# A change to a kernel

A Trainium2 kernel in Tile. Each change is traced through the code before it is run; then its result is given, and at the end why.

## The inputs

From the reference program:

~~~python
D_MODEL = 1024
BATCH = 1
SEQ = 1024
DEPTH = 1
N_SB_HEADS = 8
SB_HEAD_DIM = 64
SB_WIDTH = N_SB_HEADS * SB_HEAD_DIM
POOL_WINDOWS = (2, 4, 8, 16)
N_POOL_GROUPS = len(POOL_WINDOWS)
POOL_GROUP_DIM = 128
POOL_WIDTH = N_POOL_GROUPS * POOL_GROUP_DIM
MIX_WIDTH = SB_WIDTH + POOL_WIDTH
IN_PROJ_WIDTH = 3 * SB_WIDTH + POOL_WIDTH
Q_BLOCK = 128
N_EXPERT_GROUPS = 4
EXPERTS_PER_GROUP = 4
N_EXPERTS = N_EXPERT_GROUPS * EXPERTS_PER_GROUP
TOP_K_IN_GROUP = 2
EXPERT_HIDDEN = 512
DEEPNORM_ALPHA = (2.0 * DEPTH) ** 0.25
DEEPNORM_BETA = (8.0 * DEPTH) ** -0.25
LN_EPS = 1e-5
N_MOD = 6
kernel_name = "hybrid_stickbreak_pool_hmoe_deepnorm_adaln"
_drawn_inputs = setup_inputs
def setup_inputs(seed: int = 0) -> dict:
    key = jax.random.key(seed)
    ks = jax.random.split(key, 20)
    f32 = jnp.float32
    n = lambda k, shape, s: jax.random.normal(k, shape, f32) * s
    d = D_MODEL
    w_in = n(ks[4], (DEPTH, d, IN_PROJ_WIDTH), d ** -0.5)
    v_cols = jnp.zeros((IN_PROJ_WIDTH,), f32).at[2 * SB_WIDTH:3 * SB_WIDTH].set(1.0)
    w_in = w_in * (1.0 + (DEEPNORM_BETA - 1.0) * v_cols)
    return {
        "x": n(ks[0], (BATCH, SEQ, d), 1.0),
        "c": n(ks[1], (BATCH, d), 1.0),
        "w_ada": n(ks[2], (DEPTH, d, N_MOD * d), 0.1 * d ** -0.5),
        "b_ada": n(ks[3], (DEPTH, N_MOD * d), 0.01),
        "w_in": w_in,
        "w_pool": n(ks[5], (DEPTH, N_POOL_GROUPS, POOL_GROUP_DIM, POOL_GROUP_DIM), POOL_GROUP_DIM ** -0.5),
        "pool_scale": 1.0 + n(ks[6], (DEPTH, POOL_WIDTH), 0.05),
        "w_out": n(ks[7], (DEPTH, MIX_WIDTH, d), DEEPNORM_BETA * MIX_WIDTH ** -0.5),
        "ln1_g": 1.0 + n(ks[8], (DEPTH, d), 0.02),
        "ln1_b": n(ks[9], (DEPTH, d), 0.02),
        "w_router_group": n(ks[10], (DEPTH, d, N_EXPERT_GROUPS), d ** -0.5),
        "b_router_group": n(ks[11], (DEPTH, N_EXPERT_GROUPS), 0.01),
        "w_router_expert": n(ks[12], (DEPTH, d, N_EXPERTS), d ** -0.5),
        "b_router_expert": n(ks[13], (DEPTH, N_EXPERTS), 0.01),
        "w_gate": n(ks[14], (DEPTH, N_EXPERTS, d, EXPERT_HIDDEN), d ** -0.5),
        "w_up": n(ks[15], (DEPTH, N_EXPERTS, d, EXPERT_HIDDEN), DEEPNORM_BETA * d ** -0.5),
        "w_down": n(ks[16], (DEPTH, N_EXPERTS, EXPERT_HIDDEN, d), DEEPNORM_BETA * EXPERT_HIDDEN ** -0.5),
        "ln2_g": 1.0 + n(ks[17], (DEPTH, d), 0.02),
        "ln2_b": n(ks[18], (DEPTH, d), 0.02),
    }
def setup_inputs(seed=0):
    import zlib
    import numpy as np
    out = dict(_drawn_inputs(seed))
    spreads = {}
    factors = {'b_ada': 6.167,
     'pool_scale': 3.402,
     'ln1_g': 24.574,
     'ln1_b': 23.372,
     'b_router_group': 200.0,
     'b_router_expert': 200.0,
     'ln2_g': 23.757,
     'ln2_b': 23.998,
     'w_router_expert': 19.226,
     'w_router_group': 6.523,
     'w_gate': 5.814,
     'w_up': 5.431,
     'w_down': 5.434}
    for name, (base, spread) in spreads.items():
        noise = np.random.default_rng([zlib.crc32(name.encode()), seed]).standard_normal(out[name].shape)
        drawn = base * np.exp(spread * noise) if base else spread * noise
        out[name] = __import__('jax').numpy.asarray(drawn.astype(out[name].dtype))
    for name, factor in factors.items():
        out[name] = (out[name] * factor).astype(out[name].dtype)
    return out
~~~

## The kernel

This version passes the check below. Parts that the changes do not touch are left out, as marked.

~~~python
from contextlib import ExitStack
import numpy as np
import concourse.bass as bass
import concourse.tile as tile
from concourse import mybir
from concourse._compat import with_exitstack
F32 = mybir.dt.float32
F32R = mybir.dt.float32r
BF16 = mybir.dt.bfloat16
I32 = mybir.dt.int32
AF = mybir.ActivationFunctionType
OP = mybir.AluOpType
PSUM = bass.MemoryType.PSUM
DRAM = bass.MemoryType.DRAM
P = 128
S = 1024
D = 1024
NT = S // P
KC = D // P
HD = 64
HB = 64
PICK = (mybir.EngineType.Pool, lambda nc: nc.gpsimd)
HALF = (slice(0, HD), slice(HD, P))
TG = 2
NPAIR = 4
ALPHA = 2.0 ** 0.25
EPS = 1e-5
NE = 16
NCH = 24
GRP = 4
NG = NCH // GRP
NOTOK = 4096
NS = 2
ND = NE - NS
L2 = 1
L4 = 2
NB = 2
PY = 1
PT = 0.0
NFILL = 47
NSB = NFILL - 2
XN = "dppdpapp"
ADS = 1
XD = ()
SGD = 0
SGA = 1
WS = "vvvv"
PRE = 0
SPLIT = 800
NSP = 5
RB = 0
TB = 1
MT = 2
MP_ = 6
TURNS = (0, 13, 1, 12, 2, 11, 3, 10, 4, 9, 5, 8, 6, 7)
LS = 800
# ... lines 57 to 60 left out
BATCH = ((1, 0), (3, 2), (5, 4), (6, 6), (7, 7))
ADA = (0, 2, 4, 6, 8, 11, 14, 17, 20)
AB = 6
WB = 3
XA0 = 4
WO = (0, 3, 6, 8)
WOP = (1, 3, 5, 7)
WL = (0, 0)
ULV = ()
XL = ((), (), (4,), (5,), (6,), (), (7,), ())
ADA2 = 4
FILL = (3, "q1", "k1", 2, "q2", "k2", 1, "q3", 0, "k3")
FS = 720
FACT = (1, 3, 4, 5, 6, 7)
FL = 2
UP = tuple(range(8))
DN = tuple(range(7, -1, -1))
ORDERS = (UP, UP, DN, DN)
WINDOWS = (2, 4, 8, 16)
def row_bcast(ap, n, off=0):
    return bass.AP(tensor=ap.tensor, offset=ap.offset + off, ap=[[0, P], [1, n]])
@with_exitstack
def hybrid_layer(ctx: ExitStack, tc: tile.TileContext, x, c, w_ada, b_ada, w_qk, w_v, w_p, w_pool,
                 pool_scale, w_out, ln1_g, ln1_b, w_r, b_r, w_moe, ln2_g, ln2_b, eye, out):
    nc = tc.nc
    consts = ctx.enter_context(tc.tile_pool(name="consts", bufs=1))
    dram = ctx.enter_context(tc.tile_pool(name="dram", bufs=1, space=DRAM))
    pss = ExitStack()
    ps = pss.enter_context(tc.tile_pool(name="ps", bufs=2, space=PSUM))
    ybuf = dram.tile([S, D], F32, name="ybuf")
    u2d = dram.tile([S, D], F32, name="u2d")
    table = dram.tile([P * P, 2], F32, name="table")
    modrow = dram.tile([32, P], F32, name="modrow")
    nc.scalar.preload_act_table_set("sigmoid_and_others")
    diff = consts.tile([P, P], I32, name="diff")
    nc.gpsimd.iota(diff, pattern=[[1, P]], base=0, channel_multiplier=-1)
    ident = consts.tile([P, P], F32, name="ident")
    nc.sync.dma_start(ident, eye)
    tri = consts.tile([P, P], BF16, name="tri")
    nc.vector.tensor_scalar(tri, diff, 0.0, None, op0=OP.is_gt)
    mlim = consts.tile([P, P], F32, name="mlim")
    nc.vector.tensor_scalar(mlim, tri, -0.5, 3.0e38, op0=OP.add, op1=OP.mult)
    zcol = consts.tile([P, 1], F32, name="zcol")
    nc.gpsimd.memset(zcol, 0.0)
    cnt_i = consts.tile([P, 16], I32, name="cnt_i")
    nc.gpsimd.iota(cnt_i, pattern=[[-1, 16]], base=16, channel_multiplier=0)
    rcnt = consts.tile([P, 16], F32, name="rcnt")
    nc.vector.tensor_copy(rcnt, cnt_i)
    nc.vector.reciprocal(rcnt, rcnt)
    sg = consts.tile([P, D], F32, name="sg")
    nhalf = consts.tile([P, 1], F32, name="nhalf")
    nc.gpsimd.memset(nhalf, -0.5)
    mod = consts.tile([P, 48], F32, name="mod")
    bada = consts.tile([P, 48], F32, name="bada")
    nc.sync.dma_start(bada, b_ada)
    pscale = consts.tile([P, 4], F32, name="pscale")
    nc.sync.dma_start(pscale, pool_scale)
    def after(a, b, c=mybir.DependencyClass.NoSync):
        tc.add_manual_dep(b.ins, a.ins.name, mybir.DependencyInfo(c, mybir.DependencyReason.DATA), reason="order")
    def layer_norm_stats(src, st):
        bn = st.tile([P, 2, 6], F32, name="bn")
        for h in range(2):
            nc.vector.bn_stats(bn[:, h], src[:, h * 512:(h + 1) * 512])
        mv = st.tile([P, 2], F32, name="mv")
        nc.vector.bn_aggr(mv, bn.rearrange("p a b -> p (a b)"))
        rs = st.tile([P, 1], F32, name="rs")
        nc.vector.tensor_scalar(rs, mv[:, 1:2], EPS, None, op0=OP.add)
        nc.gpsimd.tensor_tensor(rs, rs, nhalf, op=OP.pow)
        return mv[:, 0:1], rs
    low, attn, ph = ExitStack(), ExitStack(), ExitStack()
    hold = ctx.enter_context(tc.tile_pool(name="hold", bufs=1))
    arena = hold.tile([P, 4, D], F32, name="arena")
    mixT = hold.tile([P, KC, S], F32, name="mixT")
    if True:
        up = ph.enter_context(tc.tile_pool(name="up", side="right", bufs=1))
        uh = up.tile([P, KC, S], F32R, name="uh")
        ul = up.tile([P, KC, S], F32R, name="ul")
        wi = ph.enter_context(tc.tile_pool(name="wi", side="right", bufs=2))
        sgl = [None]
        def load_w(src, raw=None, m="av"):
            raw_first = raw is not None
            if raw is None:
                raw = wi.tile([P, KC, P], F32, name="wraw", bufs=1)
            nc.sync.dma_start(raw, src)
            h = wi.tile([P, KC, P], F32R, name="wh")
# ... lines 146 to 153 left out
            l = wi.tile([P, KC, P], F32R, name="wl")
            (nc.vector if m[1] == "v" else nc.gpsimd).tensor_sub(l, raw, h)
            return h, l
        def evac_q(q):
            return lambda p, cs: nc.scalar.activation(q[:, cs], p, AF.Copy, scale=HD ** -0.5)
        def evac_k(*kk):
            def f(p, cs):
                for k, h, l in zip(kk, HALF, HALF[::-1]):
                    nc.scalar.activation(k[h, cs], p[h], AF.Copy)
                    nc.vector.tensor_sub(k[l, cs], p[h], k[h, cs])
            return f
        Q, K = {}, {}
        def new_q(cpair):
            qk = qk1 if cpair % 2 else qk0
            Q[cpair] = qk.tile([P, S], F32, name="q")
            return evac_q(Q[cpair])
        def new_k(cpair):
            qk = qk1 if cpair % 2 else qk0
            K[cpair] = (qk.tile([P, S], F32R, name="ka"), qk.tile([P, S], F32R, name="kb"))
            return evac_k(*K[cpair])
        def ada(d, wt):
            nc.sync.dma_start(wt, w_ada[d])
            nc.vector.tensor_tensor_reduce(wt, wt, sg, 1.0, bada[:, d:d + 1], op0=OP.mult, op1=OP.add,
                                           accum_out=mod[:, d:d + 1])
        with ExitStack() as p1:
            wvp = p1.enter_context(tc.tile_pool(name="wvp", side="right", bufs=1))
            wvl = wvp.tile([P, KC, 512], F32R, name="wvl")
            wvh = wvp.tile([P, KC, 512], F32R, name="wvh")
            def v_mm(pv, i, k):
                ts = slice(i * P, (i + 1) * P)
                nc.tensor.matmul(pv, uh[:, k, ts], wvh[:, k], start=k == 0, stop=False)
                nc.tensor.matmul(pv, uh[:, k, ts], wvl[:, k], start=False, stop=False)
                nc.tensor.matmul(pv, ul[:, k, ts], wvh[:, k], start=False, stop=k == KC - 1)
            def half_mm(k, n, zqk, pv):
                cs = slice(n * 512, (n + 1) * 512)
                for (h, l), o in ((wq, zqk[:, :512]), (wk, zqk[:, 512:])):
                    nc.tensor.matmul(o, h[:, k], uh[:, k, cs], start=k == 0, stop=False)
                    nc.tensor.matmul(o, h[:, k], ul[:, k, cs], start=False, stop=False)
                    nc.tensor.matmul(o, l[:, k], uh[:, k, cs], start=False, stop=k == KC - 1)
                for i in range(4):
                    v_mm(pv[i], 4 * n + i, k)
            def modulate(k, n):
                cs = slice(n * 512, (n + 1) * 512)
                s1, h1 = mod[:, 8 + k:9 + k], mod[:, k:k + 1]
                nc.scalar.activation(uh[:, k, cs], xT[:, k, cs], AF.Identity, bias=h1, scale=s1)
                nc.vector.tensor_scalar(xT[:, k, cs], xT[:, k, cs], s1, h1, op0=OP.mult, op1=OP.add)
                (nc.vector if (k, n) in ULV else nc.gpsimd).tensor_sub(ul[:, k, cs], xT[:, k, cs], uh[:, k, cs])
            def accumulators():
                zqk, zv = ps.tile([P, 1024], F32, name="zz"), ps.tile([P, 1024], F32, name="zz")
                return zqk, [ps.tile([P, 512], F32, name="mm") for _ in range(2)] + [zv[:, :512], zv[:, 512:]]
            xT = mixT
            with ExitStack() as p0:
                adap = p0.enter_context(tc.tile_pool(name="adap", bufs=AB))
                st = p0.enter_context(tc.tile_pool(name="st", bufs=3))
                cc = st.tile([P, KC], F32, name="cc", bufs=1)
                nc.sync.dma_start(cc, c)
                sc = st.tile([P, KC], F32, name="sc", bufs=1)
                nc.scalar.activation(sc, cc, AF.Sigmoid)
                nc.vector.tensor_mul(sc, sc, cc)
                cb = adap.tile([P, KC, P], F32, name="wada")
                nc.vector.tensor_copy(cb, sc[:, :, None].to_broadcast([P, KC, P]))
                pz = ps.tile([P, 1024], F32, name="zz")
                for k in range(KC):
# ... lines 217 to 221 left out
                def x_tile(i):
                    xt = arena[:, i] if i < 4 else adap.tile([P, D], F32, name="wada")
                    nc.sync.dma_start(xt, x[i * P:(i + 1) * P])
                    mean, rs = layer_norm_stats(xt, st)
                    nb = st.tile([P, 1], F32, name="nb")
                    if XN[i] != "a":
                        nc.vector.tensor_scalar(nb, mean, -1.0, None, op0=OP.mult)
                        eng = nc.gpsimd if XN[i] == "p" else nc.vector
                        eng.tensor_scalar(xt, xt, nb, rs, op0=OP.add, op1=OP.mult)
                    else:
                        nc.vector.tensor_scalar(nb, mean, rs, -1.0, op0=OP.mult, op1=OP.mult)
                        nc.scalar.activation(xt, xt, AF.Identity, bias=nb, scale=rs)
                    for g in range(2):
                        pt = ps.tile([P, 4, P], F32, name="tr")
# ... lines 236 to 247 left out
                def load_qk(r):
                    ww[r] = load_w(w_qk[r], adap.tile([P, KC, P], F32, name="wada"), WS[2 * r:2 * r + 2])
# ... lines 250 to 255 left out
                for k in range(KC):
                    wvr = adap.tile([P, 512], F32, name="wvr", bufs=WB)
# ... lines 258 to 260 left out
                    ada(8 + k, arena[:, k % 4] if k >= 4 else adap.tile([P, D], F32, name="wada"))
                    ada(k, adap.tile([P, D], F32, name="wada"))
# ... lines 263 to 274 left out
            V = ctx.enter_context(tc.tile_pool(name="vp", bufs=1)).tile([P, NPAIR, NT, P], F32, name="V")
            qk0 = low.enter_context(tc.tile_pool(name="qk0", bufs=1))
            qe, ke = new_q(0), new_k(0)
            def evacuate(n, zqk, pv):
                cs = slice(n * 512, (n + 1) * 512)
                qe(zqk[:, :512], cs)
                ke(zqk[:, 512:], cs)
                for i in range(4):
                    nc.scalar.activation(V[:, :, 4 * n + i], pv[i].rearrange("p (c t) -> p c t", c=NPAIR), AF.Copy)
            def load_f(f):
                return load_w(w_p[f] if isinstance(f, int) else w_qk[2 * int(f[1]) + (f[0] == "k")])
# ... lines 286 to 294 left out
        qk1 = low.enter_context(tc.tile_pool(name="qk1", bufs=1))
        ap = attn.enter_context(tc.tile_pool(name="ap", bufs=4))
        qsp = attn.enter_context(tc.tile_pool(name="qsp", bufs=1))
        pps = ExitStack()
        pp = pps.enter_context(tc.tile_pool(name="pp", bufs=1))
        npool = pps.enter_context(tc.tile_pool(name="npool", bufs=NB))
        QS = []
        for r in range(2):
            q = qsp.tile([P, 4, P], F32R, name=f"qs{r}")
            nc.vector.tensor_copy(q, zcol[:, :, None].to_broadcast([P, 4, P]))
            QS.append(q)
        def s0(cp, i):
            ts = slice(i * P, (i + 1) * P)
            qs = QS[(cp * NT + i) % 2]
            q = Q[cp]
            for hd, r in enumerate(HALF):
                nc.scalar.activation(qs[r, 2 * hd], q[r, ts], AF.Copy)
                nc.vector.tensor_sub(qs[r, 2 * hd + 1], q[r, ts], qs[r, 2 * hd])
                nc.vector.tensor_copy(qs[HALF[1 - hd], 2 * hd], q[r, ts])
        ST = {}
        def s1(cp, i, hd):
# ... lines 316 to 319 left out
            zz = ps.tile([P, 1024], F32, name="zz")[:, a:a + nk]
# ... lines 321 to 327 left out
            if t < NSB:
                E, N = arena[:, t % 4], npool.tile([P, S], F32, name="N")
            else:
                E, N = zz, arena[:, t % 4]
                nc.gpsimd.memset(N[:, 0:1], 0.0)
            ST[cp, i, hd] = (zz, E, N)
        def s1b(cp, i, hd):
            nk = S - i * P
            zz, E, N = ST[cp, i, hd]
            nc.vector.tensor_tensor(zz[:, :P], zz[:, :P], mlim, op=OP.min)
            nc.scalar.activation(N[:, 1:nk], zz[:, :nk - 1], AF.Sigmoid, scale=-1.0)
            nc.scalar.activation(E[:, :nk], zz, AF.Sigmoid)
        def s2(cp, i, hd):
            nk = S - i * P
            zz, E, N = ST[cp, i, hd]
            nc.vector.tensor_tensor_scan(N[:, 1:nk], N[:, 1:nk], zcol.to_broadcast([P, nk - 1]), 1.0, op0=OP.mult,
                                         op1=OP.add)
        def s3(cp, i, hd):
            nk = S - i * P
            zz, E, N = ST[cp, i, hd]
            if E is zz:
                nc.vector.tensor_mul(N[:, 1:nk], E[:, 1:nk], N[:, 1:nk])
                ST[cp, i, hd] = (zz, N, N)
                return
            cut = max(1, int(nk * PT))
            if cut > 1:
                nc.gpsimd.tensor_mul(E[:, 1:cut], E[:, 1:cut], N[:, 1:cut])
            nc.vector.tensor_mul(E[:, cut:nk], E[:, cut:nk], N[:, cut:nk])
        evn = [0]
        def s4(cp, i, hd):
# ... lines 358 to 360 left out
            for g in range(0, nb, 4):
                n = min(4, nb - g)
                AT = ap.tile([P, 4, P], F32, name="AT", bufs=4)
                ATs.append(AT)
                pt = ps.tile([P, 4, P], F32, name="tr")
# ... lines 366 to 375 left out
            po = ps.tile([P, 512], F32, name="mm")
# ... lines 377 to 382 left out
        def pool_group(g, wf):
            w = WINDOWS[g]
            pT = pp.tile([P, S], F32, name="pT")
            wpl = pp.tile([P, P], F32, name="wpl")
            nc.sync.dma_start(wpl, w_pool[:, g])
            yield from proj_steps(wf, lambda p, cs: nc.scalar.activation(pT[:, cs], p, AF.Copy))
            side.append(pool_tail(g, pT, wpl))
        def pool_tail(g, pT, wpl):
# ... lines 391 to 411 left out
            for n in range(2):
                cs = slice(n * 512, (n + 1) * 512)
                pm = ps.tile([P, 512], F32, name="mm")
# ... lines 415 to 417 left out
        def proj_steps(wf, evac):
            h, l = wf
            for n in range(2):
                cs = slice(n * 512, (n + 1) * 512)
                po = ps.tile([P, 512], F32, name="mm")
                for k in range(KC):
                    nc.tensor.matmul(po, h[:, k], uh[:, k, cs], start=k == 0, stop=False)
                    nc.tensor.matmul(po, h[:, k], ul[:, k, cs], start=False, stop=False)
                    nc.tensor.matmul(po, l[:, k], uh[:, k, cs], start=False, stop=k == KC - 1)
                    if k == KC - 1:
                        evac(po, cs)
                    yield 3
        def fillers():
            seq = FILL
            wn = w_first
            for n, f in enumerate(seq):
                wf = wn
                if n + 1 < len(seq):
                    wn = load_f(seq[n + 1])
                if isinstance(f, int):
                    yield from pool_group(f, wf)
                else:
                    cp = int(f[1])
                    yield from proj_steps(wf, new_k(cp) if f[0] == "k" else new_q(cp))
# ... lines 442 to 482 left out
        pt = ps.tile([P, 512], F32, name="tr")
        nc.tensor.transpose(pt[:32, :P], mod[:, 16:48], ident)
        rowsb = consts.tile([P, P], F32, name="rowsb")
# ... lines 486 to 490 left out
    XG = [vrow[3], vrow[1], vrow[0]]
    G1R, SH2R, S2R, G2R = (row_bcast(modrow[:], D, r * D) for r in range(4))
    p3s = ExitStack()
    p3 = p3s.enter_context(tc.tile_pool(name="p3", side="right", bufs=1))
    wos = ExitStack()
    wo = wos.enter_context(tc.tile_pool(name="wo", side="right", bufs=1))
    woh = wo.tile([P, KC, D], F32R, name="woh")
    wol = wo.tile([P, KC, D], F32R, name="wol")
    rows = wo.tile([P, 5, D], F32, name="rows")
    g1, b1, sc2, h2, gate1 = (rows[:, r] for r in range(5))
    def load_wout(ks):
        for k in ks:
            wt = (vrow[0], vrow[1], sg)[k % 3]
            nc.sync.dma_start(wt, w_out[:, k])
            nc.scalar.activation(woh[:, k], wt, AF.Copy)
            (nc.gpsimd if k in WOP else nc.vector).tensor_sub(wol[:, k], wt, woh[:, k])
# ... lines 507 to 513 left out
    wr = rt.tile([P, KC, 32], F32, name="wr")
    T = rt.tile([P, P, 2], F32, name="T")
# ... lines 516 to 519 left out
    sel = rt.tile([P, 20], F32, name="sel")
    nc.vector.tensor_scalar(sel, sel_i, 0.0, None, op0=OP.is_equal)
    nc.sync.dma_start(wr, w_r)
    br = rt.tile([P, 20], F32, name="br")
    nc.sync.dma_start(br, row_bcast(b_r, 20))
    ones = rt.tile([P, P], BF16, name="ones")
    nc.vector.memset(ones, 1.0)
    w4i = rt.tile([P, 4], I32, name="w4i")
    nc.gpsimd.iota(w4i, pattern=[[-1, 4]], base=4, channel_multiplier=0)
    w4 = rt.tile([P, 4], F32, name="w4")
    nc.vector.tensor_copy(w4, w4i)
    L = rt.tile([P, NT, 20], F32, name="L")
    row_i = diff
    nc.gpsimd.iota(row_i, pattern=[[1, P]], base=0, channel_multiplier=0)
    turn_of = rt.tile([1, ND], F32, name="turn_of")
    for p, r in enumerate(TURNS):
        nc.gpsimd.memset(turn_of[:, p:p + 1], float(r))
    eidx = rt.tile([P, 16], F32, name="eidx")
    nc.vector.tensor_copy(eidx, row_i[:, :16])
    tok = rt.tile([P, 2], F32, name="tok")
    tok_i = rt.tile([P, 2], I32, name="tok_i")
# ... lines 541 to 543 left out
    pay = rt.tile([P, NT, 2, 2], F32, name="pay")
    for n, i in enumerate(ORDERS[3]):
        nc.gpsimd.iota(pay.bitcast(I32)[:, n, :, 0], pattern=[[0, 2]], base=i * P, channel_multiplier=1)
    slot = rt.tile([P, NT, 2], I32, name="slot")
    mcum = rt.tile([P, NT + 1, 16], BF16, name="mcum")
# ... lines 549 to 555 left out
    XR = [vrow[0], vrow[1], Q[2]]
    MH = [p3.tile([P, KC, P], F32R, name="mh"), K[2][0].rearrange("p (k t) -> p k t", k=KC)]
    ML = [p3.tile([P, KC, P], F32R, name="ml"), K[2][1].rearrange("p (k t) -> p k t", k=KC)]
    AX = sg
    order = ORDERS[3]
    def inv_std(var, scale):
        nc.vector.tensor_scalar(var, var, scale, EPS, op0=OP.mult, op1=OP.add)
        nc.gpsimd.tensor_tensor(var, var, nhalf, op=OP.pow)
    def square_sum(xt, nm):
        sq = p3.tile([P, 1], F32, name="sq", bufs=2)
        junk = p3.tile([P, D], BF16, name="junk")
        nc.scalar.activation(junk, xt, AF.Square, bias=nm, accum_out=sq)
        inv_std(sq, 1.0 / D)
        return sq
    def bn_sum(xt):
        bn = p3.tile([P, 2, 6], F32, name="bn")
        for h in range(2):
            nc.vector.bn_stats(bn[:, h], xt[:, h * 512:(h + 1) * 512])
        mv = p3.tile([P, 2], F32, name="mv", bufs=2)
        nc.vector.bn_aggr(mv, bn.rearrange("p a b -> p (a b)"))
        nc.vector.tensor_scalar(mv[:, 0:1], mv[:, 0:1], -1.0, None, op0=OP.mult)
        inv_std(mv[:, 1:2], 1.0)
        return mv[:, 0:1], mv[:, 1:2]
    def affine(xt, nm, rs, g, b, cut, order=lambda *a: None):
        v, p = slice(0, cut), slice(cut, D)
        order("d", nc.vector.scalar_tensor_tensor(xt[:, v], xt[:, v], nm, g[:, v], op0=OP.add, op1=OP.mult))
        nc.vector.scalar_tensor_tensor(xt[:, v], xt[:, v], rs, b[:, v], op0=OP.mult, op1=OP.add)
        order("p", nc.gpsimd.tensor_scalar(xt[:, p], xt[:, p], nm, rs, op0=OP.add, op1=OP.mult))
        nc.gpsimd.tensor_mul(xt[:, p], xt[:, p], g[:, p])
        nc.gpsimd.tensor_add(xt[:, p], xt[:, p], b[:, p])
    def wout_pre(n):
        ts = slice(order[n] * P, (order[n] + 1) * P)
        nc.sync.dma_start(XR[n % 3], x[ts])
        for ks in (slice(0, 3), slice(4, 8)):
            split_mix(n, ks)
    def split_mix(n, ks):
        ts = slice(order[n] * P, (order[n] + 1) * P)
        mh = MH[n % 2]
        nc.scalar.activation(mh[:, ks], mixT[:, ks, ts], AF.Copy)
        nc.vector.tensor_sub(ML[n % 2][:, ks], mixT[:, ks, ts], mh[:, ks])
    def wout_mm(n):
# ... lines 597 to 604 left out
        hs = p3.tile([P, 2], F32, name="hs", bufs=2)
        ks = (0, 1, 2, 4, 5, 6, 7, 3)
        for h in range(2):
            cs = slice(h * 512, (h + 1) * 512)
            pm = ps.tile([P, 512], F32, name="mm")
# ... lines 610 to 622 left out
        else:
            nm = p3.tile([P, 1], F32, name="nm", bufs=2)
# ... lines 625 to 627 left out
        sx = p3.tile([P, 1], F32, name="sx", bufs=2)
# ... lines 629 to 632 left out
        else:
            nm = p3.tile([P, 1], F32, name="nm", bufs=2)
# ... lines 635 to 639 left out
    def wout_tail(n):
# ... lines 641 to 643 left out
        for g in range(2):
            if n >= NT - 2:
                pt = ps.tile([P, KC, P], F32, name="zz")[:, :4]
            else:
                pt = ps.tile([P, 4, P], F32, name="tr")
# ... lines 649 to 654 left out
        pr = ps.tile([P, 512], F32, name="tr")
# ... lines 656 to 659 left out
        pr2 = ps.tile([P, 512], F32, name="tr")
# ... lines 661 to 665 left out
    def route(j0, j1):
# ... lines 667 to 669 left out
        t = lambda name, *sh, dt=F32: p3.tile([P, n, *sh], dt, name=f"{name}{n}", tag=f"r_{name}")
        X = mybir.AxisListType.X
        def first_max(v, k, m, oh):
            full = [P, n, k, 4]
            nc.vector.tensor_reduce(m, v, axis=X, op=OP.max)
            nc.vector.tensor_tensor(oh, v, m[:, :, :, None].to_broadcast(full), op=OP.is_equal)
            nc.vector.tensor_mul(oh, oh, w4[:, None, None, :].to_broadcast(full))
            km = t(f"km{k}", k)
            nc.vector.tensor_reduce(km, oh, axis=X, op=OP.max)
            nc.vector.tensor_tensor(oh, oh, km[:, :, :, None].to_broadcast(full), op=OP.is_equal)
# ... lines 680 to 689 left out
        M = M.rearrange("p n c g j -> p n c (g j)")
# ... lines 691 to 709 left out
        if last:
            junk = p3.tile([P, D], BF16, name="junk").bitcast(F32)
            MP = junk[:, 3 * P:3 * P + 64].rearrange("p (c e k) -> p c e k", c=2, e=16)
# ... lines 713 to 715 left out
        pr = ps.tile([P, 512], F32, name="tr")
# ... lines 717 to 722 left out
        R = p3.tile([P, D], BF16, name="junk").bitcast(F32)[:, :n * 16].rearrange("p (n e) -> p n e", e=16)
# ... lines 724 to 746 left out
    def rank_experts(m):
        pc = ps.tile([P, 512], F32, name="tr")
        nc.tensor.matmul(pc[:, :16], ones, m, start=True, stop=True)
        key = L[0:1, 0, :ND]
        g = p3.tile([P, D], BF16, name="junk").bitcast(F32)[0:1, :ND * ND].rearrange("p (a b) -> p a b", a=ND)
        full = [1, ND, ND]
        nc.vector.scalar_tensor_tensor(key, pc[0:1, NS:16], 16.0, eidx[0:1, NS:], op0=OP.mult, op1=OP.add)
        nc.vector.tensor_tensor(g, key[:, None, :].to_broadcast(full), key[:, :, None].to_broadcast(full), op=OP.is_gt)
        nc.vector.tensor_reduce(rank_of, g, axis=mybir.AxisListType.X, op=OP.add)
    def by_place(out, v, g):
        full = [1, ND, ND]
        yield nc.vector.tensor_tensor(g, turn_of[:, :, None].to_broadcast(full), rank_of[:, None, :].to_broadcast(full),
                                op=OP.is_equal)
        nc.vector.tensor_mul(g, g, v[:, None, :].to_broadcast(full))
        with nc.allow_low_precision(reason="small integers"):
            nc.vector.tensor_reduce(out, g, axis=mybir.AxisListType.X, op=OP.add)
    placed = []
    def place(pr, junk, MP, M, i):
        t = lambda name, *sh, dt=F32: p3.tile([P, *sh], dt, name=name)
        X = mybir.AxisListType.X
        rank, row, blk, bo = t("rank", 2, dt=I32), t("row", 2, dt=I32), t("blk", 2, dt=I32), t("bo", 2, NT)
        nc.vector.tensor_mul(M, M, pr[:, None, :16].to_broadcast([P, 2, 16]))
        with nc.allow_low_precision(reason="ranks are small integers"):
            nc.vector.tensor_reduce(rank, M, axis=X, op=OP.add)
        nc.vector.tensor_scalar(row, rank, P - 1, None, op0=OP.bitwise_and)
        nc.vector.tensor_scalar(blk, rank, 7, None, op0=OP.logical_shift_right)
        nc.vector.tensor_tensor(bo, row_i[:, None, :NT].to_broadcast([P, 2, NT]),
                                blk[:, :, None].to_broadcast([P, 2, NT]), op=OP.is_equal)
        if not placed:
            placed.append(ps.tile([P, 512], F32, name="mm")[:, :2 * P].rearrange("p (s c) -> p s c", c=2))
        acc = placed[0]
        B = junk[:, P:3 * P].rearrange("p (b c) -> p b c", b=NT)
        hots = ((rowsb, t("hot", NT, 32)), (junk[:, :P], B))
        for ch, (A, B) in enumerate(hots):
            full = [P, NT, 32]
            nc.vector.tensor_tensor(A, row_i, row[:, ch:ch + 1].to_broadcast([P, P]), op=OP.is_equal)
            nc.vector.tensor_mul(B, bo[:, ch, :, None].to_broadcast(full),
                                 MP[:, ch].rearrange("p e c -> p (e c)")[:, None, :].to_broadcast(full))
            nc.tensor.matmul(acc.rearrange("p s c -> p (s c)"), A, B.rearrange("p b c -> p (b c)"),
                             start=ch == 0 and i == FIRST_PLACED, stop=ch == 1 and i == NT - 1)
# ... lines 787 to 790 left out
    NL, NH = 11, 3
    RAW = [arena[:, 2 * a:2 * a + 2].rearrange("p a (c n) -> p (a c) n", n=512) for a in range(2)]
    RAW += [mixT[:, 2 * a:2 * a + 2].rearrange("p a (c n) -> p (a c) n", n=512) for a in range(4)]
    def load_group(m):
        e, g = divmod(m, NG)
        gs = slice(g * GRP, (g + 1) * GRP)
        if e < NS:
            return nc.sync.dma_start(RAW[m % NL], w_moe[e, :, gs])
        r = nc.values_load(perm[0:1, e - NS:e - NS + 1], engines=[mybir.EngineType.SP], min_val=0, max_val=NE - 1)
        return nc.sync.dma_start(RAW[m % NL], w_moe[bass.ds(r, 1), :, gs].rearrange("o p c n -> (o p) c n"))
    FIRST_PLACED = min(a for n, a in BATCH if n == a)
# ... lines 802 to 805 left out
    def advance_queue(n):
        while n > 0 and queue:
            if next(queue[0], queue) is queue:
                queue.pop(0)
            n -= 1
    pending = []
    def push(n):
        def gen():
            for i, _ in enumerate(wout_mm(n)):
                if i == RB and pending:
                    next(pending.pop(0))
                if n == NT - 1 and i == TB:
                    wout_tail(n - 1)
                yield
            if 1 <= n < NT - 1 or TB > 3:
                wout_tail(n - 1)
            yield 1
        queue.append(gen())
    pushed = 0
    for t in range(nfill, len(units) + L4):
# ... lines 826 to 842 left out
    ring = moe.enter_context(tc.tile_pool(name="ring", bufs=1))
    RAW += [ring.tile([P, GRP, 512], F32, name=f"raw{i}") for i in range(len(RAW), NL)]
    LR = [ring.tile([P, GRP, 512], F32R, name=f"LR{i}") for i in range(NH)]
    HR = [ring.tile([P, GRP, 512], F32R, name=f"HR{i}") for i in range(NH)]
    XA = [[ring.tile([P, KC, P], F32R, name=f"xa{a}{i}") for i in range(2)] for a in range(2)]
# ... lines 848 to 854 left out
    pc = ps.tile([P, 512], F32, name="tr")
    nc.tensor.matmul(pc[:, :16], ones, mcum[:, NT], start=True, stop=True)
    nc.vector.tensor_copy(cntf, pc[0:1, :16])
    cnt = consts.tile([1, 16], I32, name="cnt")
    nc.vector.tensor_copy(cnt, pc[0:1, :16])
    cntmax = consts.tile([1, 1], I32, name="cntmax")
    nc.vector.tensor_reduce(cntmax, pc[0:1, :16], axis=mybir.AxisListType.X, op=OP.max)
    nblk = consts.tile([1, 16], I32, name="nblk")
# ... lines 863 to 866 left out
    ps = ctx.enter_context(tc.tile_pool(name="ps2", bufs=2, space=PSUM))
    act = moe.enter_context(tc.tile_pool(name="act", bufs=2))
    xb = act.tile([P, KC, HB], F32, name="xb", bufs=1)
# ... lines 870 to 873 left out
    def note(k, ins):
        newest[k] = ins
        return ins
    def split_group(s):
        m = NG * (s // NSP) + s % NSP
        r, l, h = RAW[m % NL], LR[s % NH], HR[s % NH]
        for a in range(2):
            cs = slice(2 * a, 2 * a + 2)
            rnd = note("a", nc.scalar.activation(h[:, cs], r[:, cs], AF.Copy))
            if s == 0:
                after(turned[0], rnd)
            sub = note("d", nc.vector.tensor_sub(l[:, cs], r[:, cs], h[:, cs]))
            if s < NH:
                after(ready, sub)
    TP = act.tile([P, 2, ND, 2], F32, name="TP", bufs=1)
    def slots(e, b, n):
        if e < NS:
            return Ti[:n, b * 16 + e, 0:1], T[:n, b * 16 + e, 1:2]
        return TP.bitcast(I32)[:n, b, e - NS, 0:1], TP[:n, b, e - NS, 1:2]
    def pick(e):
        r = nc.values_load(perm[0:1, e - NS:e - NS + 1], engines=[PICK[0]], min_val=0, max_val=NE - 1)
        src = Ti.rearrange("p (b e) c -> p b e c", e=16)[:, 0:2, bass.ds(r, 1)]
        PICK[1](nc).tensor_copy(TP.bitcast(I32)[:, :, e - NS:e - NS + 1], src)
    def gather(e, b, rows=P):
        return nc.gpsimd.indirect_dma_start(
            out=XG[2 if b else e % 2][:rows], out_offset=None, in_=u2d[:],
            in_offset=bass.IndirectOffsetOnAxis(ap=slots(e, b, rows)[0], axis=0),
            bounds_check=S - 1, oob_is_err=False)
    def prep(e):
        h, l = XA[e % 2]
        for g in range(2):
            pt = ps.tile([P, 4, P], F32, name="tr")
            for j in range(4):
                nc.tensor.transpose(pt[:, j], XG[e % 2][:, (4 * g + j) * P:(4 * g + j + 1) * P], ident)
            gs = slice(4 * g, 4 * g + 4)
            note("a", nc.scalar.activation(h[:, gs], pt, AF.Copy))
            note("d", nc.vector.tensor_sub(l[:, gs], pt, h[:, gs]))
    def prep_tail():
        for g in range(2):
            pt = ps.tile([P, 4, HB], F32, name="tr")
            for j in range(4):
                nc.tensor.transpose(pt[:, j], XG[2][:HB, (4 * g + j) * P:(4 * g + j + 1) * P], ident[:HB, :HB])
            note("a", nc.scalar.activation(xb[:, 4 * g:4 * g + 4], pt, AF.Copy))
    def fold(t, src):
        nc.scalar.activation(t, src[HB:], AF.Copy)
        nc.vector.tensor_add(t, t, src[:HB])
        return t
    def behind(k, ins):
        if k in newest:
            after(newest[k], ins)
    stores = []
    def fin_stats(i, y):
        if i in FACT:
            nm, var = mod[:, i:i + 1], mod[:, 8 + i:9 + i]
            junk = act.tile([P, D], F32, name="y", bufs=1)
            behind("a", nc.scalar.activation(junk, y, AF.Copy, scale=-1.0 / D, accum_out=nm))
            behind("a", nc.scalar.activation(junk, y, AF.Square, bias=nm, accum_out=var))
            return nm, var
        bn = act.tile([P, 2, 6], F32, name="bn")
        for h in range(2):
            behind("d", nc.vector.bn_stats(bn[:, h], y[:, h * 512:(h + 1) * 512]))
        mv = mod[:, 32 + 2 * i:34 + 2 * i]
        nc.vector.bn_aggr(mv, bn.rearrange("p a b -> p (a b)"))
        return mv[:, 0:1], mv[:, 1:2]
    def fin_rs(i, nm, var):
        rs, nb = mod[:, 16 + i:17 + i], mod[:, 24 + i:25 + i]
        if i in FACT:
            nc.gpsimd.tensor_scalar(rs, var, 1.0 / D, EPS, op0=OP.mult, op1=OP.add)
        else:
            nc.gpsimd.tensor_scalar(rs, var, EPS, None, op0=OP.add)
            nc.gpsimd.tensor_scalar(nm, nm, -1.0, None, op0=OP.mult)
        nc.gpsimd.tensor_tensor(rs, rs, nhalf, op=OP.pow)
        nc.gpsimd.tensor_tensor(nb, nm, rs, op=OP.mult)
        return nm, rs, nb
    def fin_out(i, y, nm, rs, nb):
        v, p = slice(0, FS), slice(FS, D)
        behind("d", nc.vector.scalar_tensor_tensor(y[:, v], y[:, v], nm, gb[:, 0, v], op0=OP.add, op1=OP.mult))
        nc.vector.scalar_tensor_tensor(y[:, v], y[:, v], rs, gb[:, 1, v], op0=OP.mult, op1=OP.add)
        behind("a", nc.scalar.activation(y[:, p], y[:, p], AF.Identity, bias=nb, scale=rs))
        nc.gpsimd.tensor_mul(y[:, p], y[:, p], gb[:, 0, p])
        nc.gpsimd.tensor_add(y[:, p], y[:, p], gb[:, 1, p])
        stores.append(nc.sync.dma_start(out[i * P:(i + 1) * P], y))
    YT = [RAW[9 + a].rearrange("p (r a) n -> p r (a n)", r=2)[:, r] for a in range(2) for r in range(2)]
    YT += [arena[:, r] for r in range(4)]
    def final(ys):
        st = []
        for i in range(NT + FL):
            if i < NT:
                st.append(fin_stats(i, ys[i]))
                yield
            if i >= FL:
                fin_out(i - FL, ys[i - FL], *st[i - FL])
                yield
            if i < NT:
                st[i] = fin_rs(i, *st[i])
    sent = [[]]
    def expert(e, n_e):
        newest.clear()
        stores.clear()
        last = e == NE - 1
        gather(e, 1, HB)
        if not last:
            gather(e + 1, 0)
        if e + NS < NE:
            pick(e + NS)
        cnts = (P, HB)
        xa_h, xa_l = XA[e % 2]
        hts = [[], []]
        def raw(g, j):
            return RAW[(NG * e + g) % NL][:, j]
        def mm_split(o, xh, xl, s, j, first, end):
            tick()
            h, l = HR[s % NH][:, j], LR[s % NH][:, j]
            nc.tensor.matmul(o, xh, h, start=first, stop=False)
            nc.tensor.matmul(o, xh, l, start=False, stop=False)
            nc.tensor.matmul(o, xl, h, start=False, stop=end)
        def split_ahead(s):
            if s + NH < NE * NSP:
                split_group(s + NH)
        def mm_pair(o, x, w, k, n):
            q = HALF[k % 2]
            nc.tensor.matmul(o[q], x, w, start=k < 2, stop=k >= n - 2)
        def whole_of_ybuf(ins):
            for o in sent[-1]:
                after(o, ins, mybir.DependencyClass.Sync)
# ... lines 999 to 1013 left out
        def tick():
            ticks[0] += 1
            n = ticks[0] - BS1
            if last and n >= 0 and n % BR1 == 0:
                next(bulk, None)
        def gate_up(half, mid=None):
            pg = ps.tile([P, 512], F32, name="mm", bufs=6)
            for k in range(KC):
                s = NSP * e + 2 * half + k // GRP
                mm_split(pg, xa_h[:, k], xa_l[:, k], s, k % GRP, k == 0, k == KC - 1)
                if mid and k in mid:
                    mid[k]()
                if k % GRP == GRP - 1:
                    split_ahead(s)
            return pg
        def gate_up_tail(half):
            pg = ps.tile([P, 512], F32, name="mm", bufs=6)
            for k in range(KC):
                mm_pair(pg, xb[:, k], raw(2 * half + k // GRP, k % GRP), k, KC)
            return pg
        def gated(b, pg):
            n = cnts[b]
            s = act.tile([P, 512], F32, name="silut" if b else "silu")[:n]
            if n == HB:
                pg = fold(s, pg)
            note("a", nc.scalar.activation(s[:, :256], pg[:, :256], AF.Silu))
            note("d", nc.vector.tensor_mul(s[:, :256], s[:, :256], pg[:, 256:]))
            return s
        def turn(b, s):
            n = cnts[b]
            pt = ps.tile([P, 2, P], F32, name="tr")
            for j in range(2):
                nc.tensor.transpose(pt[:, j, :n], s[:, j * P:(j + 1) * P], ident[:n, :n])
            if b == 0 and not hts[0]:
                hh = act.tile([P, 2, 2, P], F32R, name="hs")
                note("a", nc.scalar.activation(hh[:, 0], pt, AF.Copy))
                note("d", nc.vector.tensor_sub(hh[:, 1], pt, hh[:, 0]))
            else:
                hh = act.tile([P, 2, P], F32, name="hh", bufs=4)[:, :, :n]
                note("a", nc.scalar.activation(hh, pt[:, :, :n], AF.Copy))
            hts[b].append(hh)
        pys = [[], []]
        whole = slice(0, 512)
        parts = [((0, whole), (1, whole))] * 2
        def down(b, g):
            for dh in range(2):
                if g == 0:
                    pys[b].append(ps.tile([P, 512], F32, name="mm", bufs=6))
                for f in range(2):
                    k, w = 2 * g + f, raw(4 + g, 2 * f + dh)
                    if b:
                        mm_pair(pys[b][dh], hts[b][g][:, f], w, k, 4)
                    elif g == 0:
                        hs = hts[0][0]
                        mm_split(pys[0][dh], hs[:, 0, f], hs[:, 1, f], NSP * e + 4, 2 * f + dh, k == 0, False)
                    else:
                        tick()
                        nc.tensor.matmul(pys[b][dh], hts[b][g][:, f], w, start=k == 0, stop=k == 3)
        prev = []
        ys_ = {}
        def new_y(b):
            ys_[b] = ytail if b else act.tile([P, D], F32, name="y", bufs=1)
        def finish(b):
# ... lines 1077 to 1080 left out
            bn = act.tile([P, 4, 6], F32, name="bn4")[:n]
            for (dh, cs), py in zip(parts[b], pys[b]):
                ys = slice(dh * 512 + cs.start, dh * 512 + cs.stop)
                if n == HB:
                    nc.scalar.activation(y[:n, ys], py[HB:], AF.Copy, scale=gate)
                    nc.vector.scalar_tensor_tensor(y[:n, ys], py[:HB], gate, y[:n, ys], op0=OP.mult, op1=OP.add)
                    nc.vector.tensor_mul(y[:n, ys], y[:n, ys], g2row[:n, ys])
                else:
                    nc.vector.scalar_tensor_tensor(y[:n, ys], py[:, cs], gate, g2row[:n, ys], op0=OP.mult, op1=OP.mult)
                nc.vector.tensor_add(y[:n, ys], y[:n, ys], yb[:, ys])
                for q in range(ys.start, ys.stop, 256):
                    nc.vector.bn_stats(bn[:, q // 256], y[:n, q:q + 256])
            mv = act.tile([P, 2], F32, name="mv")[:n]
            nc.vector.bn_aggr(mv, bn.rearrange("p a b -> p (a b)"))
            nc.vector.tensor_scalar(mv[:, 0:1], mv[:, 0:1], -1.0, None, op0=OP.mult)
            nc.vector.tensor_scalar(mv[:, 1:2], mv[:, 1:2], EPS, None, op0=OP.add)
            nc.gpsimd.tensor_tensor(mv[:, 1:2], mv[:, 1:2], nhalf[:n], op=OP.pow)
            affine(y[:n], mv[:, 0:1], mv[:, 1:2], gb[:n, 0], gb[:n, 1], LS)
        def emit(b):
            if last:
                return finish(b)
            n = cnts[b]
            y = ys_[b]
            gate = slots(e, b, n)[1]
            for (dh, cs), py in zip(parts[b], pys[b]):
                ys = slice(dh * 512 + cs.start, dh * 512 + cs.stop)
                if n == HB:
                    nc.scalar.activation(y[:n, ys], py[HB:], AF.Copy, scale=gate)
                    nc.vector.scalar_tensor_tensor(y[:n, ys], py[:HB], gate, y[:n, ys], op0=OP.mult, op1=OP.add)
                    nc.vector.tensor_mul(y[:n, ys], y[:n, ys], g2row[:n, ys])
                else:
                    nc.vector.scalar_tensor_tensor(y[:n, ys], py[:, cs], gate, g2row[:n, ys], op0=OP.mult, op1=OP.mult)
        def send(b):
            n = cnts[b]
            sc = nc.gpsimd.indirect_dma_start(
                out=out if last else ybuf[:], out_offset=bass.IndirectOffsetOnAxis(ap=slots(e, b, n)[0], axis=0),
                in_=ys_[b][:n], in_offset=None, bounds_check=S - 1, oob_is_err=False,
                **({} if last else dict(compute_op=OP.add)))
            for o in stores if last else ():
                after(o, sc, mybir.DependencyClass.Sync)
            for o in sent[-1]:
                after(o, sc, mybir.DependencyClass.Sync)
            for o in prev:
                tc.declare_no_dep(sc.ins, o.ins, reason="tokens of one expert are distinct")
            prev.append(sc)
        rest(0)
        pa0 = gate_up(0)
# ... lines 1128 to 1148 left out
        for _ in bulk if last else ():
            pass
        emit(0)
        send(0)
        with tc.If(n_e > P):
            turn(1, b1)
            down(1, 0)
            down(1, 1)
            emit(1)
        newest.clear()
        refill(range(NG * e + 4, NG * e + 6))
        send(1)
        sent.append(prev)
    def refill(ms):
        for m in ms:
            if m + NL < NE * NG:
                load_group(m + NL)
    g0 = gather(0, 0)
# ... lines 1167 to 1171 left out
    ytail = act.tile([P, D], F32, name="ytail", bufs=1)
    nc.gpsimd.memset(ytail, 0.0)
    for e in range(NE):
        src = cnt[0:1, e:e + 1] if e < NS else cntp[0:1, e - NS:e - NS + 1]
        n_e = nc.values_load(src, min_val=0, max_val=S)
        if e == 0:
            scratch = act.tile([P, D], F32, name="y", bufs=1)[0:1, :2 * ND * ND].rearrange("p (r a b) -> p r a b", r=2, a=ND)
# ... lines 1179 to 1183 left out
    def overflow(e, b, done=None):
        idx = act.tile([P, 1], I32, name="oidx", bufs=1)
        gate = act.tile([P, 1], F32, name="ogate", bufs=1)
# ... lines 1187 to 1198 left out
        for g in range(2):
            pt = ps.tile([P, 4, P], F32, name="tr")
# ... lines 1201 to 1204 left out
        for half in range(2):
            pg = ps.tile([P, 512], F32, name="mm", bufs=6)
            for k in range(KC):
                nc.tensor.matmul(pg, xf[:, k], RAW[2 * half + k // GRP][:, k % GRP], start=k == 0, stop=k == KC - 1)
            sg_ = act.tile([P, 256], F32, name="silu")
            nc.scalar.activation(sg_, pg[:, :256], AF.Silu)
            nc.vector.tensor_mul(sg_, sg_, pg[:, 256:])
            pt = ps.tile([P, 2, P], F32, name="tr")
            for j in range(2):
                nc.tensor.transpose(pt[:, j], sg_[:, j * P:(j + 1) * P], ident)
            nc.scalar.activation(hT[:, 2 * half:2 * half + 2], pt, AF.Copy)
        y = act.tile([P, D], F32, name="y", bufs=1)
        for dh in range(2):
            cs = slice(dh * 512, (dh + 1) * 512)
            py = ps.tile([P, 512], F32, name="mm", bufs=6)
# ... lines 1220 to 1226 left out
    with tc.If(top > P + HB):
        with tc.For_i(0, NE, 1) as e:
            nb = nc.values_load(nblk[0:1, bass.ds(e, 1)], min_val=0, max_val=NT)
            with tc.For_i(2, nb, 1) as b:
                overflow(e, b)
            n_e = nc.values_load(cnt[0:1, bass.ds(e, 1)], min_val=0, max_val=S)
            with tc.If(n_e > P + HB):
                overflow(e, 1, slice(0, HB))
        newest.clear()
        e = nc.values_load(perm[0:1, ND - 1:ND], min_val=0, max_val=NE - 1)
        overflow(e, 0)
        overflow(e, 1, slice(HB, P))
# ... lines 1239 to 1243 left out
def layouts(inp):
# ... lines 1245 to 1263 left out
    out["b_r"] = f(np.concatenate([np.asarray(inp["b_router_group"])[0],
                                   np.asarray(inp["b_router_expert"])[0]]))
    wg, wu = (np.asarray(inp[n])[0].reshape(NE, KC, P, 2, 256) for n in ("w_gate", "w_up"))
    wd = np.asarray(inp["w_down"])[0].reshape(NE, 4, P, 2, 512)
    w_moe = np.empty((NE, P, NCH, 512), np.float32)
    gu = w_moe[:, :, :16].reshape(NE, P, 2, KC, 2, 256)
    gu[:, :, :, :, 0] = wg.transpose(0, 2, 3, 1, 4)
    gu[:, :, :, :, 1] = wu.transpose(0, 2, 3, 1, 4)
    w_moe[:, :, 16:] = wd.transpose(0, 2, 1, 3, 4).reshape(NE, P, 8, 512)
    out["w_moe"] = w_moe
    out["eye"] = np.eye(P, dtype=np.float32)
    return out
_INS = ["x", "c", "w_ada", "b_ada", "w_qk", "w_v", "w_p", "w_pool", "pool_scale", "w_out", "ln1_g", "ln1_b",
        "w_r", "b_r", "w_moe", "ln2_g", "ln2_b", "eye"]
def kernel(**inputs):
# ... lines 1279 to 1283 left out
    for name in _INS:
        a = lay[name]
        arrays[f"in_{name}_dram"] = a
        args.append(nc.dram_tensor(f"in_{name}_dram", a.shape, mybir.dt.from_np(a.dtype), kind="ExternalInput").ap())
    args.append(nc.dram_tensor("out_0_dram", (S, D), F32, kind="ExternalOutput").ap())
# ... lines 1289 to 1293 left out
~~~

## The check

Each version is built for the chip and then run in the instruction-level simulator with its race detector on. The run must end, and the outputs must be finite and agree with the reference within bounds. A version can fail by a data race, a semaphore race, a deadlock, NaN or inf, wrong values, a read of memory that it has not written, or a refusal by the build. The simulator fills memory that was never written with NaN and refuses most reads of bytes that still belong to an earlier tile. Tile gives a tile its slot at its first write; tiles of one tag take their slots in the order in which the code first writes them, while other ready work may be reordered; a deadlock over slots is found when the kernel is built. The race detector takes semaphore waits and drains, with what follows from them, as order. Queue order serves between TensorE's matmuls and transposes, except in the row-tile case below; on another engine it does not order a compute instruction's write after an earlier compute instruction's read, whatever the distance. It also counts as data races, when nothing orders them, two engines on one PSUM bank and 32-partition quadrant, reads included; two matmuls from different row tiles of one tiling mode into one bank and quadrant; and two Pool instructions in which different Q7 cores both read or both write the same 16 partitions, the cores being counted from each operand's start partition. A wait on an engine's compute instruction covers its earlier compute instructions. Most reads of SBUF or PSUM bytes last written under another tensor's name are refused, padding included.

## Change 1, to the kernel above

~~~diff
--- before.py
+++ after.py
@@ -71,8 +71,7 @@
 ADA2 = 4
 FILL = (3, "q1", "k1", 2, "q2", "k2", 1, "q3", 0, "k3")
 FS = 720
-FACT = (1, 3, 4, 5, 6, 7)
-FL = 2
+FACT = (1, 3, 4, 5, 7)
 UP = tuple(range(8))
 DN = tuple(range(7, -1, -1))
 ORDERS = (UP, UP, DN, DN)
@@ -928,24 +927,21 @@
             junk = act.tile([P, D], F32, name="y", bufs=1)
             behind("a", nc.scalar.activation(junk, y, AF.Copy, scale=-1.0 / D, accum_out=nm))
             behind("a", nc.scalar.activation(junk, y, AF.Square, bias=nm, accum_out=var))
-            return nm, var
+            return
         bn = act.tile([P, 2, 6], F32, name="bn")
         for h in range(2):
             behind("d", nc.vector.bn_stats(bn[:, h], y[:, h * 512:(h + 1) * 512]))
         mv = mod[:, 32 + 2 * i:34 + 2 * i]
         nc.vector.bn_aggr(mv, bn.rearrange("p a b -> p (a b)"))
-        return mv[:, 0:1], mv[:, 1:2]
-    def fin_rs(i, nm, var):
-        rs, nb = mod[:, 16 + i:17 + i], mod[:, 24 + i:25 + i]
-        if i in FACT:
-            nc.gpsimd.tensor_scalar(rs, var, 1.0 / D, EPS, op0=OP.mult, op1=OP.add)
-        else:
-            nc.gpsimd.tensor_scalar(rs, var, EPS, None, op0=OP.add)
-            nc.gpsimd.tensor_scalar(nm, nm, -1.0, None, op0=OP.mult)
-        nc.gpsimd.tensor_tensor(rs, rs, nhalf, op=OP.pow)
+        nc.vector.tensor_scalar(mod[:, i:i + 1], mv[:, 0:1], -1.0, None, op0=OP.mult)
+        nc.vector.tensor_scalar(mod[:, 8 + i:9 + i], mv[:, 1:2], float(D), None, op0=OP.mult)
+    def fin_rs(a, b):
+        nm, var, rs, nb = (mod[:, 8 * r + a:8 * r + b] for r in range(4))
+        nc.gpsimd.tensor_scalar(rs, var, 1.0 / D, EPS, op0=OP.mult, op1=OP.add)
+        nc.gpsimd.tensor_tensor(rs, rs, nhalf.to_broadcast([P, b - a]), op=OP.pow)
         nc.gpsimd.tensor_tensor(nb, nm, rs, op=OP.mult)
-        return nm, rs, nb
-    def fin_out(i, y, nm, rs, nb):
+    def fin_out(i, y):
+        nm, rs, nb = (mod[:, 8 * r + i:8 * r + i + 1] for r in (0, 2, 3))
         v, p = slice(0, FS), slice(FS, D)
         behind("d", nc.vector.scalar_tensor_tensor(y[:, v], y[:, v], nm, gb[:, 0, v], op0=OP.add, op1=OP.mult))
         nc.vector.scalar_tensor_tensor(y[:, v], y[:, v], rs, gb[:, 1, v], op0=OP.mult, op1=OP.add)
@@ -956,16 +952,21 @@
     YT = [RAW[9 + a].rearrange("p (r a) n -> p r (a n)", r=2)[:, r] for a in range(2) for r in range(2)]
     YT += [arena[:, r] for r in range(4)]
     def final(ys):
-        st = []
-        for i in range(NT + FL):
-            if i < NT:
-                st.append(fin_stats(i, ys[i]))
+        half = NT // 2
+        for i in range(half):
+            fin_stats(i, ys[i])
+            yield
+        fin_rs(0, half)
+        for i in range(half):
+            fin_stats(half + i, ys[half + i])
+            yield
+            if i < half - 1:
+                fin_out(i, ys[i])
                 yield
-            if i >= FL:
-                fin_out(i - FL, ys[i - FL], *st[i - FL])
-                yield
-            if i < NT:
-                st[i] = fin_rs(i, *st[i])
+        fin_rs(half, NT)
+        for i in range(half - 1, NT):
+            fin_out(i, ys[i])
+            yield
     sent = [[]]
     def expert(e, n_e):
         newest.clear()
@@ -1146,9 +1147,9 @@
         down(0, 1)
         new_y(1)
         new_y(0)
+        emit(0)
         for _ in bulk if last else ():
             pass
-        emit(0)
         send(0)
         with tc.If(n_e > P):
             turn(1, b1)
~~~

### Trace

1. The diff, hunk by hunk.
 - Constants: `FACT` loses 6 and `FL` goes. Row block 6 moves from ScalarE sums to VectorE `bn_stats`.
 - `fin_stats`: returns nothing. The bn branch gains two VectorE `tensor_scalar` writes, into `mod` columns i and 8+i.
 - `fin_rs(a, b)`: three Pool instructions over column ranges of `mod`, with `nhalf` broadcast.
 - `fin_out(i, y)`: takes nm, rs and nb from `mod` columns i, 16+i and 24+i.
 - `final`: two halves of four blocks each, with a new sequence of yields.
 - `expert`: `emit(0)` moves in front of the loop that drains `bulk`. It touches pool tag `y` (`bufs=1`), the list `stores` and the order with `send(0)`.

2. Columns of `mod` [P, 48]. `(mod[:, 8 * r + a:8 * r + b] for r in range(4))` gives, for (0, 4), nm 0:4, var 8:12, rs 16:20, nb 24:28; for (4, 8), nm 4:8, var 12:16, rs 20:24, nb 28:32. `mv` for i is 32+2i:34+2i, so i=0 has 32:34, i=6 has 44:46, and the end is at most 48. No ranges overlap. `fin_out` for i=7 reads 7, 23 and 31, all inside the second range. The indices agree.

3. Is every column written before the ranged Pool read? First half: i=0 and 2 take the bn branch and write columns 0, 8 and 2, 10; i=1 and 3 take the ScalarE branch through `accum_out=nm` and `accum_out=var`, writing 1, 9 and 3, 11. `fin_rs(0, half)` is traced after all four. Second half: 4, 5 and 7 come from ScalarE, 6 from VectorE, and `fin_rs(half, NT)` is traced after stats 7. Both producers precede the read in the trace, and Tile derives the semaphores from these accesses. Nothing is unwritten.

4. Do the two kinds of var agree? The ScalarE branch has nm = -sum/D and var = sum of (y+nm)², so the Pool's `1.0 / D` then `EPS` gives variance plus EPS. The bn branch now stores `float(D)` times the variance, and the Pool divides it back: 1024 is a power of two, so nothing is lost. nm there is the mean times -1.0, now on VectorE. `nb` = nm · rs, which matches `bias=nb, scale=rs`. Values are unchanged apart from the method for block 6.

5. Operand legality. The Pool operands are SBUF fp32 [P, 4]; `nhalf.to_broadcast([P, b - a])` repeats a [P, 1] column with a step of 0 on an input only. No PSUM operand reaches Pool. The chain rs written, rs read and rewritten by pow, rs read for nb keeps each partition on its own Q7 core, and Tile tracks these accesses. The new VectorE `tensor_scalar` reads of `mv` follow `bn_aggr` on the same engine; the Trainium skill's VectorE page says the pipeline drain does not make such a read safe, so a wait is needed, and Tile's tracking of read after write supplies it.

6. `final` by hand. Nexts 1 to 4 are stats 0 to 3. Next 5 runs `fin_rs(0, 4)` and stats 4; 6 is out 0; 7 stats 5; 8 out 1; 9 stats 6; 10 out 2; 11 stats 7. At i=3 the test `i < half - 1` is false, so next 12 runs `fin_rs(4, 8)` and out 3; 13 to 16 are outs 4 to 7. Each block is stored once: 0, 1, 2 and then 3 to 7. No out precedes its `fin_rs`.

7. The move of `emit(0)`. For the last expert `emit(0)` is `finish(0)`, which writes `ys_[0]`, an `act.tile` named `y` with `bufs=1`. Does a later bulk step want that slot? `fin_stats` for i in FACT writes `junk`, also named `y`, `bufs=1`. If such a step came after `finish(0)`, junk would wait for the release of `ys_[0]`, which needs `send(0)`. `send(0)` has `after(o, sc, Sync)` on every entry of `stores`, and that block's store needs the statistics that write junk. That would be a cycle found at build. Before the change the drain came first, so junk always preceded `ys_[0]`.

8. Can a FACT step remain at that point? The last one is stats 7, at next 11. Ticks before `emit(0)` in the last expert: `mm_split` ticks 8 times in each of two `gate_up` halves, 4 times in `down(0, 0)`, and `down(0, 1)` ticks 4 times: 24 in all. `if last and n >= 0 and n % BR1 == 0` advances `bulk` at each qualifying tick. With BR1 = 1, eleven advances are reached when BS1 is at most 14; with BR1 = 2, when BS1 is at most 4. The values of BS1 and BR1 and the creation of `bulk` are in left-out lines, so the count is not settled here. The sequence does bring stats 7 forward from next 13 to 11, leaving outs alone behind it; outs allocate no tile.

9. If only outs remain, does `finish(0)` in front of them close another cycle? `fin_out` works in place on `ys[i]`, in `RAW[9]`, `RAW[10]` and `arena`. Expert 15 uses groups 90 to 95, slots 2 to 7 of 11, so `YT` (slots 9, 10, 0, 1) does not meet its weights. `finish(0)` reads `pys[0]`, whose matmuls are all issued, and `yb`, whose source line is left out. The `behind` edges run from earlier split instructions only. Nothing in the outs waits on `send(0)`.

10. Order of output writes. `bulk` is still drained before `send(0)`, so `stores` holds all eight entries when the loop `for o in stores if last else ()` adds its Sync edges. The scatter into `out` therefore still follows every dense row store, and the rows it replaces stay replaced. `send(1)` sees the same full list. This closes the DRAM race.

11. PSUM. `final` takes no PSUM tile. `finish(0)` reads `pys[0]` as before, only traced earlier against SBUF work, so the bank use stays the same.

12. Forecast. Columns, scaling, legality and output order all close. The riskiest new access is the write of `ys_[0]` in tag `y` ahead of remaining bulk steps: it is safe when stats 7 has run within the 24 ticks, which eleven advances suffice for, and a slot deadlock at build otherwise. The printed count leaves room for those eleven advances, so a pass is the likelier outcome, with deadlock as the alternative.

Verdict before the run: it passes the check (chance of passing: 66 in 100).

### Result

The version deadlocked.

~~~text
DeadlockException: Deadlock detected!
Tile y_9340 (needed by I-9341, InstActivation from kernel.py::928) is waiting for a slot of tag 'y' (without tag= or offset=, a tile's tag is its name) of pool 'act' (bufs=1); all of that tag's slots are held by y_9320.
If the tiles on a line above must be live at the same time, raise bufs= for their tag or give some of them another tag.
  line 1290, in kernel: with tile.TileContext(nc) as tc:
~~~

## Trying a fix

Step 7 found this cycle. `y_9340` is `junk`, first written by the ScalarE Copy at line 928; `y_9320` is `ys_[0]`, held until `send(0)`, which waits for the stores behind those statistics. The moved `emit(0)` set it off. Draining `bulk` first restores an order independent of `BS1` and `BR1`.

~~~diff
--- before.py
+++ after.py
@@ -1148,7 +1148,7 @@
         new_y(1)
         new_y(0)
-        emit(0)
         for _ in bulk if last else ():
             pass
+        emit(0)
         send(0)
         with tc.If(n_e > P):
~~~

Every `junk` of `bulk` is now written before `finish(0)` first writes `ys_[0]`, so each is released without `send(0)`, and the one slot of tag `y` passes on in order. The ranged `fin_rs`, the constants and the new sequence in `final` stay. No tile or byte is added. The remaining risk is a fault in the batched statistics that the build-time deadlock hid; their columns, scaling and in-place row use all recount correctly, so a pass is likely. Chance of passing: 88 in 100.

The patched version passed the check.

The pass confirms that draining `bulk` before `emit(0)` removes the deadlock; the patched version was not run on a chip. The patch cures the fault for the check. It gives up one part of the change, the early `emit(0)`, and keeps the batched `fin_rs`, the new `FACT` and the new `final`. That `y_9320` is `ys_[0]` is read from the order of the code, since the message names only the tag.

## Why change 1 failed

The rule, from the check's text, is that tiles of one tag are first written in the written order. A tile in a tag with `bufs=1` therefore cannot be followed by another whose result its own release awaits. In the passing kernel the drain stood in front of `emit(0)`, so every `junk` of `bulk` came before `ys_[0]`, however many row steps the ticks had left.

On a chip. The build stops while the instructions are being ordered, so no program exists and nothing reaches a chip.

The trace in hindsight. Step 7 named the exact cycle. Step 8 then left it open, and step 12 turned "eleven advances suffice" into a likely pass: "The printed count leaves room for those eleven advances". Room is not evidence; the start and spacing of the advances were assumed favourable.

The printed code gave a reason for doubt. The drain loop, run for the last expert, has work only if `bulk` still holds steps there, and FACT steps run to row 7, the last statistics of all. One FACT step left over is enough to close the cycle, so the move removed the only printed guarantee.

Step 8's 24 ticks recount correctly as 8 + 8 + 4 + 4, and stats 7 does fall on the eleventh `next`. Its bounds, `BS1` at most 14 for `BR1 = 1` and at most 4 for `BR1 = 2`, also hold. Step 9's search for another cycle asked about outs only, which assumed the point at issue. Its sentence that the `behind` edges run "from earlier split instructions only" is false: `note` also records instructions of `gated`, `turn` and `prep`. Those are earlier instructions too, so the slip has no part in this deadlock.

To carry over. When a change moves the first write of a `bufs=1` tile ahead of a loop that drains a generator, check whether the generator can still allocate that tag and whether the tile's release depends on the generator's results. If so, forecast a deadlock unless printed lines prove those steps are already done.
